# A change to a kernel

A Trainium2 kernel in Tile. Each change is traced through the code before it is run; then its result is given, and at the end why.

## The inputs

From the reference program:

~~~python
D_MODEL = 1024
BATCH = 1
SEQ = 1024
DEPTH = 1
RWKV_WIDTH = D_MODEL // 2
RWKV_HEAD = 64
RWKV_HEADS = RWKV_WIDTH // RWKV_HEAD
DECAY_RANK = 64
AAA_RANK = 64
GATE_RANK = 128
RWKV_SPLITS = (RWKV_WIDTH, 2 * RWKV_WIDTH, 3 * RWKV_WIDTH,
               3 * RWKV_WIDTH + DECAY_RANK, 3 * RWKV_WIDTH + DECAY_RANK + AAA_RANK)
N_RWKV_COLS = 3 * RWKV_WIDTH + DECAY_RANK + AAA_RANK + GATE_RANK
LNX_EPS = 64e-5
S5_WIDTH = D_MODEL // 2
S5_GROUP = 16
S5_GROUPS = S5_WIDTH // S5_GROUP
S5_STATE = 64
STEP_MIN = 1e-3
STEP_MAX = 1e-1
N_IN_COLS = N_RWKV_COLS + S5_WIDTH + 2 * D_MODEL
D_FF = 256 * ((8 * D_MODEL // 3 + 255) // 256)
CONV_WIDTH = 3
NORM_EPS = 1e-6
kernel_name = 'hybrid_rwkv7_s5_gated_merge_convffn'
~~~

The reference program's inputs, by name, type and shape:

~~~text
x: float32 [1, 1024, 1024]
norm_mix_pre: float32 [1, 1024]
norm_mix_post: float32 [1, 1024]
norm_ffn_pre: float32 [1, 1024]
norm_ffn_post: float32 [1, 1024]
w_in: float32 [1, 1024, 4352]
b_gate: float32 [1, 2048]
rwkv_shift_mu: float32 [1, 1792]
rwkv_w0: float32 [1, 512]
rwkv_w2: float32 [1, 64, 512]
rwkv_a0: float32 [1, 512]
rwkv_a2: float32 [1, 64, 512]
rwkv_g2: float32 [1, 128, 512]
rwkv_k_k: float32 [1, 512]
rwkv_k_a: float32 [1, 512]
rwkv_r_k: float32 [1, 8, 64]
rwkv_lnx_w: float32 [1, 512]
rwkv_lnx_b: float32 [1, 512]
s5_a_re: float32 [1, 32, 64]
s5_a_im: float32 [1, 32, 64]
s5_b_re: float32 [1, 32, 64, 16]
s5_b_im: float32 [1, 32, 64, 16]
s5_c_re: float32 [1, 32, 16, 64]
s5_c_im: float32 [1, 32, 16, 64]
s5_d: float32 [1, 512]
s5_log_step: float32 [1, 32]
s5_w_glu: float32 [1, 512, 512]
s5_b_glu: float32 [1, 512]
w_branch_rwkv: float32 [1, 512, 1024]
w_branch_s5: float32 [1, 512, 1024]
w_out: float32 [1, 1024, 1024]
ffn_w_up: float32 [1, 1024, 5632]
ffn_conv_w: float32 [1, 3, 5632]
ffn_conv_b: float32 [1, 5632]
ffn_w_down: float32 [1, 2816, 1024]
~~~

## The kernel

This version passes the check below. Parts that the changes do not touch are left out, as marked.

~~~python
import math
from contextlib import ExitStack
import numpy as np
import concourse.bass as bass
import concourse.tile as tile
from concourse import mybir
F32 = mybir.dt.float32
F32R = mybir.dt.float32r
I32 = mybir.dt.int32
AF = mybir.ActivationFunctionType
ALU = mybir.AluOpType
AX = mybir.AxisListType
PSUM = bass.MemoryType.PSUM
DRAM = bass.MemoryType.DRAM
D = 1024
T = 1024
# ... lines 17 to 20 left out
CDEC = math.exp(-0.5)
HALF = (slice(0, 64), slice(64, 128))
# ... lines 23 to 25 left out
VEC = {}
# ... lines 27 to 34 left out
CST = {}
# ... lines 36 to 59 left out
class Kern:
# ... lines 61 to 68 left out
    def nm(self, s):
        self.n += 1
        return f"{s}_{self.n}"
# ... lines 72 to 78 left out
        return self.ps.tile([128, 1024], F32, tag="mm", name=self.nm("mm"), bufs=2)
# ... lines 80 to 83 left out
        return self.ps.tile([128, 512], F32, tag="gm", name=self.nm("gm"), bufs=self.ngm)
    def rp(self, shape=(128, 512)):
        return self.ps.tile(list(shape), F32, tag="rp", name=self.nm("rp"), bufs=2)
    def chp(self, par=None):
        tag = "ch" if par is None else f"ch{par}"
        return self.ps.tile([128, 512], F32, tag=tag, name=self.nm("ch"), bufs=2)
    def cz(self):
        return [self.psx.tile([128, 512], F32, tag=f"cz{k}", name=self.nm("cz"), bufs=2) for k in range(2)]
    def chk(self):
        return self.psx.tile([128, 1024], F32, tag="chk", name=self.nm("chk"), bufs=2)
    def vec(self, name, i):
        o, _ = VEC[name]
        return self.vecs[:, o + i:o + i + 1]
    def cst(self, name):
        o, n = CST[name]
        return self.csts[:, o:o + n]
    def rsqrt(self, x, n, tag):
        nc = self.nc
        V = nc.vector
        y = self.small.tile([128, n], F32, tag=tag + "y", name=self.nm("rsy"), bufs=2)
        h = self.small.tile([128, n], F32, tag=tag + "h", name=self.nm("rsh"), bufs=2)
        yi = y.bitcast(I32)
        V.tensor_scalar(yi, x.bitcast(I32), 1, None, ALU.logical_shift_right)
        V.tensor_scalar(yi, yi, -1.0, float(0x5F3759DF), ALU.mult, ALU.add)
        for _ in range(3):
            V.tensor_tensor(h, y, y, ALU.mult)
            V.scalar_tensor_tensor(h, h, -0.5, x, ALU.mult, ALU.mult)
            V.scalar_tensor_tensor(y, h, 1.5, y, ALU.add, ALU.mult)
        return y
# ... lines 113 to 129 left out
    def mm3_steps(self, ps, w, wk, xh, xl):
        wh, wl = w
        n = len(xh)
        for k in range(n):
# ... lines 134 to 137 left out
            mm = self.nc.tensor.matmul
# ... lines 139 to 143 left out
        for _ in self.mm3_steps(*args):
            pass
    def drive(self, lanes):
        lanes = [[prio, gen, 0.0] for prio, gen in lanes]
        while lanes:
            for lane in lanes:
                prio, gen, ready = lane
                if self.fill and not self.pause and self.credit < 0:
                    continue
                if ready() if callable(ready) else ready <= self.now:
                    with self.tc.high_priority(prio):
                        r = next(gen, None)
                    if r is None:
                        lanes.remove(lane)
                    else:
                        self.now += r[0]
                        self.credit -= PACE * r[0] * (r[2] if len(r) > 2 else 1)
                        lane[2] = r[1] if callable(r[1]) else self.now + r[1]
                    break
            else:
                if not self.background():
                    t = [x[2] for x in lanes if not callable(x[2])]
                    assert t, "no lane can run"
                    self.now = min(t)
# ... lines 168 to 180 left out
    def split(self, hi, lo, x, eng=None):
        self.nc.scalar.copy(hi, x)
        (eng or self.nc.vector).tensor_tensor(lo, x, hi.bitcast(F32), ALU.subtract)
    def split_half(self, hi, lo, x, eng=None):
        self.nc.scalar.mul(hi, x, 0.5)
        self.nc.vector.scalar_tensor_tensor(lo, x, 0.5, hi.bitcast(F32), ALU.mult, ALU.subtract)
    def hsplit(self, x, k, hp, half=False, eng=None):
        hi = hp.tile([128, 512], F32R, tag=f"hh{k}", name=self.nm("hh"), bufs=1)
        lo = hp.tile([128, 512], F32R, tag=f"hl{k}", name=self.nm("hl"), bufs=1)
# ... lines 190 to 192 left out
        for tb in range(4):
# ... lines 194 to 199 left out
    def square_into(self, acc, x):
        sq = self.tm()
# ... lines 202 to 210 left out
        for tb in range(4):
            self.nc.tensor.matmul(bc[:, tb * 128:(tb + 1) * 128], y[:, tb:tb + 1].to_broadcast([128, 128]),
                                  self.cst("ident"), start=tb == 0, stop=True, skip_group_check=True)
    def setup(self):
# ... lines 215 to 236 left out
        self.ka_h = self.const.tile([128, n], F32, name="ka_h")
        self.ka_1 = self.const.tile([128, n], F32, name="ka_1")
        nc.vector.tensor_scalar(self.ka_h, self.vecs[:, o:o + n], 0.5, None, ALU.mult)
        nc.vector.tensor_scalar(self.ka_1, self.vecs[:, o:o + n], -0.5, 1.0, ALU.mult, ALU.add)
    def s5_setup(self):
        nc, V = self.nc, self.nc.vector
# ... lines 243 to 245 left out
        with self.tc.tile_pool(name="s5tmp", bufs=1) as pool:
# ... lines 247 to 365 left out
            ar = c.tile([128, 9, 32], F32, name="s5ar")
# ... lines 367 to 402 left out
    def s5_tables(self, b, d):
        nc, V, G, A = self.nc, self.nc.vector, self.nc.gpsimd, self.nc.scalar
        s, a = self.s5, self.a
        g8 = slice(b * 8, b * 8 + 8)
        mm = nc.tensor.matmul
# ... lines 408 to 410 left out
        def small():
# ... lines 412 to 439 left out
        V.tensor_tensor(cb[:, :, 1:9, :], cb[:, :, 1:9, :], ct2[:, :, 1:9, :], ALU.subtract)
        yield 0, T_TAB if b else T_TAB0
        wT = self.s5p.tile([128, 8, 3, 64], F32, tag="wT", name=self.nm("wT"))
        ps = self.chk().rearrange("p (g n) -> p g n", n=128)
        for g in range(8):
            nc.tensor.transpose(ps[:, g], w[:, g], self.cst("ident"))
        A.copy(wT[:, :, 0:2, :], ps.rearrange("p g (a n) -> p g a n", n=64))
        A.mul(wT[:, :, 2, :], ps[:, :, 0:64], -1.0)
        yield 1.0, 0
        kpad = self.s5p.tile([16, 8, 15, 16], F32, tag="kpad", name=self.nm("kpad"))
        G.memset(kpad[:, :, 0:7, :], 0.0)
        ps = self.chk().rearrange("p (g n) -> p g n", n=128)
        for g in range(8):
            mm(ps[0:16, g], bb[:, g, :], ca[:, g, 0:8, :], start=g % 4 == 0, stop=True, skip_group_check=True)
        A.copy(kpad[:, :, 7:15, :], ps[0:16].rearrange("p g (j c) -> p g j c", c=16))
        dg = self.s5p.tile([16, 8, 16], F32, tag="dg", name=self.nm("dg"))
        o, _ = CST["ident"]
        V.tensor_tensor(dg, self.csts[0:16, o:o + 16].unsqueeze(1).to_broadcast([16, 8, 16]),
                        s["d"][:, g8].unsqueeze(2).to_broadcast([16, 8, 16]), ALU.mult)
# ... lines 459 to 463 left out
        nrow = self.cst("nrow").unsqueeze(1).to_broadcast([128, 8, 128])
        def bc_n(x):
            return x[:, g8].unsqueeze(2).to_broadcast([128, 8, 128])
        V.tensor_tensor(ph, nrow, bc_n(s["fh"]), ALU.mult)
        V.tensor_scalar(cs, ph, MAGIC, -MAGIC, ALU.add, ALU.add)
        V.tensor_tensor(ph, ph, cs, ALU.subtract)
# ... lines 470 to 472 left out
        V.tensor_tensor(ph, ph, cs, ALU.subtract)
        A.activation(cs, ph, AF.Abs)
        A.activation(sn, ph, AF.Sin, scale=SIN_SCALE)
        A.activation(cs, cs, AF.Sin, bias=self.hpi, scale=-SIN_SCALE)
        d.update(ca=ca, cb=cb, cs=cs, sn=sn, toep=toep, wT=wT)
        yield 1.8, T_TRIG
    def s5_batch(self, b, d, ys):
        nc, V, G, A = self.nc, self.nc.vector, self.nc.gpsimd, self.nc.scalar
        s = self.s5
        mm = nc.tensor.matmul
# ... lines 483 to 485 left out
        G.memset(z[:, :, 0:1], 0.0)
        rot = self.t4(shape=(128, 8, 128))
        yield 0, T_US
        p1, p2 = (self.chk().rearrange("p (g n) -> p g n", n=128) for _ in range(2))
        for p, o in ((p1, 0), (p2, 1)):
            for g in range(8):
                mm(p[:, g], wT[:, g, o:o + 2, :], u8[:, g, :], start=g % 4 == 0, stop=True, skip_group_check=True)
        r2 = self.t4(shape=(128, 8, 128))
        V.tensor_tensor(rot, p1, cs, ALU.mult)
        V.tensor_tensor(r2, p2, sn, ALU.mult)
        V.tensor_tensor(rot, rot, r2, ALU.add)
        for g in range(8):
            gg = b * 8 + g
            V.tensor_tensor_scan(z[:, g, 1:128], s["rho"][:, gg:gg + 1].to_broadcast([128, 127]),
                                 rot[:, g, 0:127], 0.0, ALU.mult, ALU.add)
        V.tensor_tensor(rot, z, sn, ALU.mult)
        V.tensor_tensor(z, z, cs, ALU.mult)
        y8 = self.t4(shape=(128, 8, 128))
        yield 3.6, T_SCAN
        ps = self.chk().rearrange("p (g n) -> p g n", n=128)
        for g in range(8):
            mm(ps[:, g], toep[:, g], u8[:, g, :], start=g % 4 == 0, stop=False, skip_group_check=True)
            mm(ps[:, g], ca[:, g, 1:9, :], z[:, g, :], start=False, stop=False, skip_group_check=True)
            mm(ps[:, g], cb[:, g, 1:9, :], rot[:, g, :], start=False, stop=True, skip_group_check=True)
        A.copy(y8, ps)
        nc.sync.dma_start(ys.rearrange("j c g n -> (j c) g n"), y8)
# ... lines 512 to 634 stand in the diff
        mt = mt.rearrange("p u (q t) -> p u q t", t=32)
        xi = self.cst("xinit").rearrange("p (s t) -> p s t", t=32)
        for u in range(2):
            V.tensor_tensor(x[:, u], xi[:, :, 0:1].to_broadcast([128, 8, 32]), mt[:, u, 0:1].to_broadcast([128, 8, 32]), ALU.mult)
        V.tensor_tensor(x, x, xi.unsqueeze(1).to_broadcast([128, 2, 8, 32]), ALU.add)
        for q in range(1, 31):
            ns, m = q // 4 + 1, 31 - q
            tm = self.tg("tm", 1, (128, 256), pool=self.rka)
            tv = tm[:, :2 * ns * m].rearrange("p (u s t) -> p u s t", t=m, u=2)
            V.tensor_tensor(tv, x[:, :, 0:ns, q:q + 1].to_broadcast([128, 2, ns, m]),
                            mt[:, :, q:q + 1, q + 1:32].to_broadcast([128, 2, ns, m]), ALU.mult)
            V.tensor_tensor(x[:, :, 0:ns, q + 1:32], x[:, :, 0:ns, q + 1:32], tv, ALU.add)
        xds = self.dram.tile([32, 2, 8, 4, 32], F32, tag="xd", name=self.nm("xd"), bufs=2)
        for rr in range(4):
            nc.gpsimd.dma_start(xds.rearrange("p u s r t -> p (u s) r t")[:, :, rr],
                                x[32 * rr:32 * rr + 32].rearrange("p u s t -> p (u s) t"))
        for u in range(2):
            for blk in range(2):
                xd = xds[16 * blk:16 * blk + 16, u].rearrange("(c h) s r t -> h (s r) c t", h=2)
# ... lines 654 to 770 stand in the diff
            for w, (_, use) in zip(ws, jobs):
                ps = self.gmp()
                yield from self.mm3_steps(ps, w, 0, [h[0] for h in self.h[th]], [h[1] for h in self.h[th]])
                use(th, ps)
    def load_x(self, th, pool):
        xs = []
        for k in range(NK):
            x = pool.tile([128, 512], F32, name=self.nm("x"), tag="x", bufs=16)
            self.nc.sync.dma_start(x, self.a["x"][k * 128:k * 128 + 128, th * 512:th * 512 + 512])
            xs.append(x)
        return xs
    def norm(self, th, xs, pool):
# ... lines 783 to 785 left out
        for k in range(0, NK, 2):
            sq = [pool.tile([128, 512], F32, tag="sq", name=self.nm("sq"), bufs=4) for _ in range(2)]
            for i in range(2):
                nc.scalar.activation(sq[i], xs[k + i], AF.Square)
            nc.vector.tensor_tensor(sq[0], sq[0], sq[1], ALU.add)
            self.sumsq(ss, sq[0], k == 0)
# ... lines 792 to 797 left out
        nc.scalar.copy(rbc, bc)
        h = []
        for k in range(NK):
            nc.vector.scalar_tensor_tensor(xs[k], xs[k], self.vec("g_mix_pre", k), rbc, ALU.mult, ALU.mult)
            h.append(self.hsplit(xs[k], k, self.hp[th], eng=nc.gpsimd if k % 2 else nc.vector))
        self.h[th] = h
        yield 1.7, 5.0
    def shifted(self, ps, mt, th):
        V = self.nc.vector
        y = self.ev()
        mu = self.vec("mu", mt)
        self.nc.scalar.activation(y, ps, AF.Identity, scale=self.mu1[:, mt:mt + 1])
        V.scalar_tensor_tensor(y[:, 1:512], ps[:, 0:511], mu, y[:, 1:512], ALU.mult, ALU.add)
        if th == 0:
            V.tensor_copy(self.last[:, mt:mt + 1], ps[:, 511:512])
        else:
            V.scalar_tensor_tensor(y[:, 0:1], self.last[:, mt:mt + 1], mu, y[:, 0:1], ALU.mult, ALU.add)
        return y
    def shifted_into(self, xs, mt):
        nc = self.nc
        def use(th, ps):
            y = self.shifted(ps, mt, th)
            if mt == 12:
                nc.scalar.activation(y[0:64], y[0:64], AF.Tanh)
            else:
                nc.scalar.activation(y, y, AF.Tanh, scale=0.5)
                nc.gpsimd.tensor_scalar(y, y, 1.0, 0.5, ALU.add, ALU.mult)
            xs.append((self.lx(), self.lx()))
            self.split(*xs[-1], y)
        return use
    def lowrank(self, xs, js):
        nc = self.nc
        for j, hb, dst in js:
            w = self.load_w(self.a["w_lr"][j])
            for th in range(2):
                for p in range(4):
                    ps = self.gmp()
                    yield from self.mm3_steps(ps, w, p, [xs[th][0]], [xs[th][1]])
                    t = self.ev()
                    if hb is None:
                        nc.scalar.copy(t, ps)
                    else:
                        nc.scalar.activation(t, ps, AF.Tanh, bias=self.hb[hb][:, p:p + 1], scale=0.5)
                    if dst is self.TZ:
                        nc.gpsimd.tensor_scalar(t, t, 1.0, 1.0, ALU.add, ALU.mult)
                    nc.sync.dma_start(dst[p][:, th * 512:th * 512 + 512], t)
    def rkv(self, p):
        for mt in (4 + p, p, 8 + p):
# ... lines 846 to 878 left out
        for th in range(2):
# ... lines 880 to 911 left out
        ps = self.gmp()
        yield from self.mm3_steps(ps, w, 0, [x[0] for x in xs], [x[1] for x in xs])
        t3 = t.rearrange("p (n j) -> p n j", j=8)
        nc.scalar.activation(t, ps, AF.Tanh, bias=self.hb["b_glu"][:, m:m + 1], scale=0.5)
# ... lines 916 to 921 left out
        ps = self.gmp()
        yield from self.mm3_steps(ps, w, 0, [b[0] for b in br], [b[1] for b in br])
# ... lines 924 to 932 left out
    def merge(self, mg):
# ... lines 934 to 947 left out
        first = []
        for i in range(NK + MGAP):
            if i < NK:
                first.append(self.hp[1].tile([128, 512], F32, tag=f"h{'lh'[i // 4]}{i % 4}", name=self.nm("hl"), bufs=1))
# ... lines 952 to 968 left out
    def merge_s5(self, first):
# ... lines 970 to 980 left out
        for m in range(NK):
# ... lines 982 to 986 left out
            first.append(self.early.tile([128, 512], F32, tag=f"ex{m}", name=self.nm("e"), bufs=1))
# ... lines 988 to 1003 left out
    def post_norm(self, src, ss, th, gain, resid, store, squares=None):
        nc = self.nc
        o = slice(th * 512, th * 512 + 512)
        xs, sq = [], []
# ... lines 1008 to 1029 left out
    def outproj(self, th, mg, mx):
        nc, hp = self.nc, self.hp[th]
        for m in range(NK):
# ... lines 1033 to 1038 left out
            sq = hp.tile([128, 512], F32, tag=f"hh{m}", name=self.nm("sq"), bufs=1)
# ... lines 1040 to 1060 left out
                y = self.y1[k] = self.y1p.tile([128, 512], F32, tag=f"y1{k}", name=self.nm("y1"), bufs=1)
# ... lines 1062 to 1068 left out
    def prep_t(self, j):
        V = self.nc.vector
# ... lines 1071 to 1075 left out
        for n in range(4):
# ... lines 1077 to 1080 left out
            hi, lo = [self.topp.tile([128, 512], F32R, tag=f"{c}{n}{j}", name=self.nm("t"), bufs=1) for c in "hl"]
# ... lines 1082 to 1087 left out
        nc.scalar.activation(y, ps, AF.Identity, bias=self.vec("cb", i), scale=self.vec("cw2", i))
# ... lines 1089 to 1098 left out
        ps = self.gmp()
        yield from self.mm3_steps(ps, w, 0, [h[0] for h in self.h[th]], [h[1] for h in self.h[th]])
# ... lines 1101 to 1112 left out
    def fast_weights(self, i, a1):
        nc, V, hp = self.nc, self.nc.vector, self.hp[1]
        L, R = slice(0, 512), slice(512, 1024)
# ... lines 1116 to 1135 left out
    def product(self, ps, w, xs, first):
        (wh, wl), o = w
        mm = self.nc.tensor.matmul
# ... lines 1139 to 1143 left out
    def fast_up(self, begun):
        V, A = self.nc.vector, self.nc.scalar
# ... lines 1146 to 1166 left out
        def first(i, d):
# ... lines 1168 to 1205 left out
    def down(self, dq0, dqf, dqt, dqa, dqs, dqb):
        nc, V, A = self.nc, self.nc.vector, self.nc.scalar
        mm = nc.tensor.matmul
# ... lines 1209 to 1243 left out
        def p1(g):
# ... lines 1245 to 1284 left out
        def product(prep, ps, first, evict, between=lambda g: None):
# ... lines 1286 to 1298 left out
        def squares(th, x):
            sq = dqa.tile([128, 512], F32, tag="sq", name=self.nm("sq"), bufs=4)
# ... lines 1301 to 1377 left out
    def build(self):
        tc, nc = self.tc, self.nc
        with tc.tile_pool(name="const", bufs=1) as self.const, tc.tile_pool(name="small", bufs=1) as self.small, \
                tc.tile_pool(name="dram", bufs=1, space=DRAM) as self.dram:
# ... lines 1382 to 1395 left out
            with tc.manual_schedule(engines={mybir.EngineType.PE}), \
                    tc.tile_pool(name="pad", bufs=1, side="right") as pad:
                self.nc.gpsimd.memset(pad.tile([128, 8], F32, name="pad"), 0.0)
                with tc.tile_pool(name="hp0", bufs=1, side="right") as hp0, \
                        tc.tile_pool(name="hp1", bufs=1, side="right") as hp1, ExitStack() as tops:
                    self.hp = (hp0, hp1)
                    with ExitStack() as low:
# ... lines 1403 to 1408 left out
                        with tc.tile_pool(name="work2", bufs=NT2B) as self.work:
                            self.mix_out(mx)
                        self.early_stack.close()
                        self.topp = tops.enter_context(tc.tile_pool(name="topp", bufs=1, side="right"))
                        self.y1p = low.enter_context(tc.tile_pool(name="y1p", bufs=1))
                        self.work = low.enter_context(tc.tile_pool(name="work3", bufs=NT2C))
                        self.y1, self.T = [None] * NK, [[] for _ in range(4)]
                        self.fill, self.fill_prio = [self.first_units(0)], 0
                        self.drive([(HP2, self.mid_norms(1, mx))])
                        self.drain()
                        for j, _ in enumerate(self.parts(self.first_units(1), 4)):
# ... lines 1420 to 1424 left out
                    with tc.tile_pool(name="upz", bufs=1) as upz, tc.tile_pool(name="ups", bufs=1) as ups, \
                            tc.tile_pool(name="upr", bufs=1) as upr, tc.tile_pool(name="upy", bufs=1) as upy:
                        self.up = dict(zg=upz, zv=upz, h0=upz, s=ups, h1=ups, l1=ups, h2=ups, l2=ups, r1=upr, r2=upr,
                                       l0=upr, y=upy)
                        self.fast_up(begun)
                with ExitStack() as st:
                    def pool(n, **k):
                        return st.enter_context(tc.tile_pool(name=n, bufs=1, **k))
# ... lines 1433 to 1436 left out
    def parts(self, gen, n):
        for i, _ in enumerate(gen):
            if i % (16 * NFIRST // n) == 0:
                yield
    def mix_out(self, mx):
        mg = []
        merge = self.merge_rk(self.first, mg)
        with self.tc.high_priority(HPW):
            next(merge)
        self.fill += [merge, self.outproj(1, mg, mx)]
        self.drive([(HP2, self.mid_norms(0, self.mx0))])
        self.drain()
    def front_half(self):
# ... lines 1450 to 1452 left out
        self.pause, self.fill_prio, self.acc = False, HPW, {}
        self.mark, self.chained = False, False
        self.s5_in_done, self.stored, self.mixed_in, self.open = -1, None, False, 0
        with tc.tile_pool(name="lxp", bufs=4) as self.lxp, tc.tile_pool(name="s5c", bufs=1) as self.s5c, \
                tc.tile_pool(name="u8p", bufs=1) as u8p, tc.tile_pool(name="eva", bufs=NEVA) as self.evp, \
                tc.tile_pool(name="psx", bufs=1, space=PSUM) as self.psx:
            self.ps, self.ngm = self.psx, 4
            self.u8 = [u8p.tile([128, 8, 128], F32, name=f"u8_{b}") for b in range(4)]
            with tc.tile_pool(name="xp", bufs=1) as xp:
                with tc.high_priority(HPN):
# ... lines 1463 to 1467 left out
                    for _ in self.norm(0, xs[0], xp):
                        pass
                    xs.append(self.load_x(1, xp))
                self.fill = [self.s5_in(xp), self.mix_in()] + [self.gate_tiles(m) for m in range(14)] + [
                    self.merge_loads(), self.gate_tiles(14, 15)]
                self.outs, self.yr = 0, []
                self.drive([(HPN, self.norm(1, xs[1], xp))])
                self.drain(lambda: self.stored == 3)
                with tc.high_priority(HP):
                    self.s5_setup()
            with tc.tile_pool(name="s5p", bufs=1) as self.s5p:
                self.s5d = [{} for _ in range(4)]
                self.tabs = self.s5_done = -1
                self.drive([(HP, self.s5_lane()), (HP, self.tab_lane())])
                self.drain(lambda: self.mixed_in and not self.open)
        self.early_stack = ExitStack()
        self.rka = self.early_stack.enter_context(tc.tile_pool(name="rka", bufs=1, side="right"))
        with tc.tile_pool(name="rk", bufs=1) as self.rk, tc.tile_pool(name="evb", bufs=NEV) as self.evp, \
# ... lines 1486 to 1496 stand in the diff
            yield 0, lambda: self.s5_in_done >= b and self.tabs >= b
            yield from self.s5_batch(b, self.s5d[b], self.YU[b])
            self.s5_done = b
    def tab_lane(self):
        for b in range(4):
            yield 0, lambda: self.s5_done >= b - 2
            yield from self.s5_tables(b, self.s5d[b])
# ... lines 1504 to 1544 stand in the diff
NEVA = 4
T_KN, T_BK, T_GR, T_INV, T_LV, T_CH = 5.0, 6.0, 2.5, 41.0, 1.0, 0.8
T_NT, T_LN, T_LE = 1.5, 18.0, 11.0
T_X = 8.0
T_N0, T_RS, T_N1, T_N2, T_N4, T_N5, T_N3 = 2.5, 4.0, 2.2, 5.0, 1.6, 40.0, 2.0
NET = 5
MGAP = 1
PACE, CREDIT = 0.8, 2.0
NLD = 10
NWH = 4
# ... lines 1555 to 1569 left out
HP, HP2 = 100000, 200000
# ... lines 1571 to 1573 left out
_INS = ("x", "w_in", "vec", "cst", "w_lr", "w_glu", "w_br", "w_out", "w_up", "w_down",
        "s5_a", "s5_ls", "s5_b", "s5_c", "s5_d")
def _layout(i):
# ... lines 1577 to 1587 left out
    vec = {"g_mix_pre": f["norm_mix_pre"], "g_mix_post": f["norm_mix_post"], "g_ffn_pre": f["norm_ffn_pre"],
           "g_ffn_post": f["norm_ffn_post"], "b_gate": f["b_gate"], "mu": f["rwkv_shift_mu"], "w0": f["rwkv_w0"],
           "a0": f["rwkv_a0"], "k_k": f["rwkv_k_k"], "k_a": f["rwkv_k_a"], "r_k": f["rwkv_r_k"].reshape(-1),
           "lnx_w": f["rwkv_lnx_w"], "lnx_b": f["rwkv_lnx_b"], "b_glu": f["s5_b_glu"],
           "cw0": f["ffn_conv_w"][0], "cw1": f["ffn_conv_w"][1], "cw2": f["ffn_conv_w"][2], "cb": f["ffn_conv_b"]}
    vec = np.concatenate([vec[n].reshape(-1, 128).T for n in VEC], axis=1)
# ... lines 1594 to 1597 left out
    return {
        "x": np.ascontiguousarray(f["x"].T), "w_in": tiles(f["w_in"]), "vec": np.ascontiguousarray(vec),
        "cst": _constants(), "w_lr": lr, "w_glu": tiles(f["s5_w_glu"]),
# ... lines 1601 to 1608 left out
def kernel(**inputs):
    import concourse.bacc as _bacc
    from concourse.bass_utils import run_bass_kernel_spmd as _run
# ... lines 1612 to 1623 left out
~~~

## The check

Each version is built for the chip and then run in the instruction-level simulator with its race detector on. The run must end, and the outputs must be finite and agree with the reference within bounds. A version can fail by a data race, a semaphore race, a deadlock, NaN or inf, wrong values, a read of memory that it has not written, or a refusal by the build. The simulator fills memory that was never written with NaN and refuses most reads of bytes that still belong to an earlier tile. Tile gives a tile its slot at its first write; tiles of one tag take their slots in the order in which the code first writes them, while other ready work may be reordered; a deadlock over slots is found when the kernel is built. The race detector takes semaphore waits and drains, with what follows from them, as order. Queue order serves between TensorE's matmuls and transposes, except in the row-tile case below; on another engine it does not order a compute instruction's write after an earlier compute instruction's read, whatever the distance. It also counts as data races, when nothing orders them, two engines on one PSUM bank and 32-partition quadrant, reads included; two matmuls from different row tiles of one tiling mode into one bank and quadrant; and two Pool instructions in which different Q7 cores both read or both write the same 16 partitions, the cores being counted from each operand's start partition. A wait on an engine's compute instruction covers its earlier compute instructions. Most reads of SBUF or PSUM bytes last written under another tensor's name are refused, padding included.

## Change 1, to the kernel above

~~~diff
--- before.py
+++ after.py
@@ -512,123 +512,129 @@
         yield 5.4, 0
     def rwkv_setup(self):
         nc = self.nc
-        self.S = [self.rk.tile([128, 2, 64], F32, name=f"S{g}") for g in range(2)]
-        for g in range(2):
-            nc.gpsimd.memset(self.S[g], 0.0)
+        self.S = self.rk.tile([128, 4, 64], F32, name="S")
+        nc.gpsimd.memset(self.S, 0.0)
         self.rkb = self.rk.tile([128, 4, 128], F32, name="rkb")
         for p in range(4):
             nc.vector.tensor_scalar(self.rkb[:, p], self.cst("ones_bd"), self.vec("r_k", p), None, ALU.mult)
     def tg(self, tag, bufs, shape=(128, 512), dt=F32, pool=None):
         return (pool or self.rk).tile(list(shape), dt, tag=tag, name=self.nm(tag), bufs=bufs)
     def rwkv_tiles(self, d, g, th):
-        d.update(g=g, th=th)
         pool = self.rk if g else self.rka
         d["ar"] = self.tg("ar", 1, (128, 2, 8, 128), pool=pool)
-        d["bk"] = self.tg("bk", 1, (128, 2, 8, 128), pool=self.rka)
+        d["bk"] = self.tg(f"bk{g}", 1, (128, 2, 8, 128), pool=self.rka)
         d["gr"] = self.tg("gr", 1, (128, 2, 8, 2, 128), pool=pool)
-        d["v"] = {}
-        d["pt"] = self.tg("pt", 2, (128, 8, 2))
+        d["V"] = self.tg(f"V{g}", 1, (128, 8, 2, 64))
         d["md"] = self.dram.tile([2, 2, 16, 32, 32], F32, tag="md", name=self.nm("md"), bufs=3)
         d["bv"] = self.dram.tile([2, 128, 512], F32, tag="bv", name=self.nm("bv"), bufs=3)
-    def rwkv_front(self, d, u):
+    def rwkv_front(self, d, g, th, pt):
         nc, V, G, A = self.nc, self.nc.vector, self.nc.gpsimd, self.nc.scalar
         mm = nc.tensor.matmul
-        o = slice(d["th"] * 512, d["th"] * 512 + 512)
-        p = 2 * d["g"] + u
-        ar, bk = d["ar"][:, u], d["bk"][:, u]
-        ar0, ar1, bk0, bk1 = ar[:, :, 0:64], ar[:, :, 64:128], bk[:, :, 0:64], bk[:, :, 64:128]
-        gf = d["gr"][:, u].rearrange("p c h t -> p (c h t)")
-        kk, yb, pe = gf[:, 0:512], gf[:, 512:1024], gf[:, 1024:1544].rearrange("p (c t) -> p c t", t=65)
+        o = slice(th * 512, th * 512 + 512)
+        ident = self.cst("ident")
         def c64(x):
             return x.rearrange("p (c t) -> p c t", t=64)
         def ld(src):
             t = self.tg("ld", NLD)
             nc.sync.dma_start(t, src[:, o])
             return t
-        k, ta, tz = (ld(x) for x in (self.RKV[4 + p], self.TA[p], self.TZ[p]))
-        G.tensor_scalar(bk1, c64(ta), self.ka_h[:, p:p + 1], self.ka_1[:, p:p + 1], ALU.mult, ALU.add)
-        G.tensor_tensor(bk1, bk1, c64(k), ALU.mult)
-        A.activation(kk, k, AF.Square, scale=self.vec("k_k", p))
+        L = []
+        for u in range(2):
+            p = 2 * g + u
+            ar, bk = d["ar"][:, u], d["bk"][:, u]
+            gf = d["gr"][:, u].rearrange("p c h t -> p (c h t)")
+            e = dict(p=p, ar=ar, bk=bk, ar0=ar[:, :, 0:64], ar1=ar[:, :, 64:128], bk0=bk[:, :, 0:64], bk1=bk[:, :, 64:128],
+                     kk=gf[:, 0:512], yb=gf[:, 512:1024], pe=gf[:, 1024:1544].rearrange("p (c t) -> p c t", t=65))
+            L.append(e)
+            e["k"], e["ta"], e["tz"] = (ld(x) for x in (self.RKV[4 + p], self.TA[p], self.TZ[p]))
+            G.tensor_scalar(e["bk1"], c64(e["ta"]), self.ka_h[:, p:p + 1], self.ka_1[:, p:p + 1], ALU.mult, ALU.add)
+            G.tensor_tensor(e["bk1"], e["bk1"], c64(e["k"]), ALU.mult)
+            A.activation(e["kk"], e["k"], AF.Square, scale=self.vec("k_k", p))
         yield 0, T_LD
-        st = self.rp((128, 4, 2))
-        for tb in range(4):
-            mm(st[:, tb], kk[:, tb * 128:(tb + 1) * 128], self.cst("ones_bd")[:, 0:128:64], start=tb == 0, stop=True,
-               skip_group_check=True)
-        y = self.small.tile([128, 8], F32, tag="sv", name=self.nm("sv"), bufs=2)
-        V.tensor_scalar(y, st.rearrange("p a b -> p (a b)"), 1e-24, None, ALU.max)
-        V.reciprocal(y, y)
-        V.tensor_tensor_scan(tz, self.cst("smask"), tz, 0.0, ALU.mult, ALU.add)
-        G.memset(pe[:, :, 0:1], 1.0)
-        A.activation(pe[:, :, 1:65], c64(tz), AF.Exp, scale=-0.5 * CDEC)
-        A.activation(tz, tz, AF.Exp, scale=0.5 * CDEC)
-        A.copy(d["pt"][:, :, u], pe[:, :, 64])
-        V.scalar_tensor_tensor(bk0, c64(ta), 1.0, c64(k), ALU.add, ALU.mult)
-        V.scalar_tensor_tensor(ar0, c64(k), self.vec("k_k", p), pe[:, :, 0:64], ALU.mult, ALU.mult)
-        V.scalar_tensor_tensor(bk0, bk0, self.vec("k_k", p), c64(tz), ALU.mult, ALU.mult)
-        r = ld(self.RKV[p])
-        yield 0.9, T_KN, 1.5
-        kb = self.rp()
-        A.copy(c64(yb), y.unsqueeze(2).to_broadcast([128, 8, 64]))
-        for tb in range(4):
-            nc.tensor.transpose(kb[:, tb * 128:(tb + 1) * 128], yb[:, tb * 128:(tb + 1) * 128], self.cst("ident"))
-        V.scalar_tensor_tensor(bk0, bk0, -0.5, c64(kb), ALU.mult, ALU.mult)
-        G.tensor_tensor(ar1, c64(r), pe[:, :, 1:65], ALU.mult)
-        G.tensor_tensor(c64(r), c64(r), bk1, ALU.mult)
-        G.tensor_tensor(bk1, bk1, c64(tz), ALU.mult)
-        v = ld(self.RKV[8 + p])
-        yield 0.5, T_BK
+        for e in L:
+            e["st"] = self.rp((128, 4, 2))
+            for tb in range(4):
+                mm(e["st"][:, tb], e["kk"][:, tb * 128:(tb + 1) * 128], self.cst("ones_bd")[:, 0:128:64], start=tb == 0,
+                   stop=True, skip_group_check=True)
+        for u, e in enumerate(L):
+            p, tz = e["p"], e["tz"]
+            y = self.small.tile([128, 8], F32, tag="sv", name=self.nm("sv"), bufs=2)
+            V.tensor_scalar(y, e["st"].rearrange("p a b -> p (a b)"), 1e-24, None, ALU.max)
+            V.reciprocal(y, y)
+            V.tensor_tensor_scan(tz, self.cst("smask"), tz, 0.0, ALU.mult, ALU.add)
+            G.memset(e["pe"][:, :, 0:1], 1.0)
+            A.activation(e["pe"][:, :, 1:65], c64(tz), AF.Exp, scale=-0.5 * CDEC)
+            A.activation(tz, tz, AF.Exp, scale=0.5 * CDEC)
+            A.copy(c64(e["yb"]), y.unsqueeze(2).to_broadcast([128, 8, 64]))
+            A.copy(pt[:, :, p], e["pe"][:, :, 64])
+            V.scalar_tensor_tensor(e["bk0"], c64(e["ta"]), 1.0, c64(e["k"]), ALU.add, ALU.mult)
+            V.scalar_tensor_tensor(e["ar0"], c64(e["k"]), self.vec("k_k", p), e["pe"][:, :, 0:64], ALU.mult, ALU.mult)
+            V.scalar_tensor_tensor(e["bk0"], e["bk0"], self.vec("k_k", p), c64(tz), ALU.mult, ALU.mult)
+            e["r"] = ld(self.RKV[p])
+        yield 0.6, T_KN, 1.5
+        for e in L:
+            e["kb"] = self.rp()
+            for tb in range(4):
+                nc.tensor.transpose(e["kb"][:, tb * 128:(tb + 1) * 128], e["yb"][:, tb * 128:(tb + 1) * 128], ident)
+        for e in L:
+            r, tz = e["r"], e["tz"]
+            V.scalar_tensor_tensor(e["bk0"], e["bk0"], -0.5, c64(e["kb"]), ALU.mult, ALU.mult)
+            G.tensor_tensor(e["ar1"], c64(r), e["pe"][:, :, 1:65], ALU.mult)
+            G.tensor_tensor(c64(r), c64(r), e["bk1"], ALU.mult)
+            G.tensor_tensor(e["bk1"], e["bk1"], c64(tz), ALU.mult)
+            e["v"] = ld(self.RKV[8 + e["p"]])
+        yield 0.9, T_BK
         gm = self.cst("gmask").unsqueeze(1).to_broadcast([128, 4, 128])
-        for q in range(2):
-            ps = [self.rp((128, 4, 128)) for h in range(2)]
-            for c in range(4 * q, 4 * q + 4):
-                for k in range(2):
-                    for h, sl in enumerate(HALF):
-                        mm(ps[h][HALF[h ^ k], c % 4], bk[sl, c, 64 * k:64 * k + 64], ar[sl, c], start=c % 4 == 0,
-                           stop=True, skip_group_check=True)
-            for h in range(2):
-                V.tensor_tensor(d["gr"][:, u, 4 * q:4 * q + 4, h], ps[h], gm, ALU.mult)
-            yield 1.8, T_GR
-        for blk in range(2):
-            for h in range(2):
-                o = 64 * h + 32 * blk
-                nc.gpsimd.dma_start(d["md"][u, blk].rearrange("(c h) q t -> h q c t", h=2)[h],
-                                    d["gr"][o:o + 32, u, :, h, 32 * blk:32 * blk + 32])
-        pb = self.rp()
-        mm(pb, self.rkb[:, p], r, start=True, stop=True)
-        V.tensor_tensor(r, pb, v, ALU.mult)
-        nc.gpsimd.dma_start(d["bv"][u], r)
-        d["v"][u] = v
-        yield 0.55, 1.5
+        for u, e in enumerate(L):
+            bk, ar = e["bk"], e["ar"]
+            for q in range(2):
+                ps = [x.rearrange("p (c t) -> p c t", t=128) for x in self.cz()]
+                for c in range(4 * q, 4 * q + 4):
+                    for k in range(2):
+                        for h, sl in enumerate(HALF):
+                            mm(ps[h][HALF[h ^ k], c % 4], bk[sl, c, 64 * k:64 * k + 64], ar[sl, c], start=c % 4 == 0,
+                               stop=True, skip_group_check=True)
+                for h in range(2):
+                    V.tensor_tensor(d["gr"][:, u, 4 * q:4 * q + 4, h], ps[h], gm, ALU.mult)
+            if u:
+                for f in L:
+                    f["pb"] = self.rp()
+                    mm(f["pb"], self.rkb[:, f["p"]], f["r"], start=True, stop=True)
+            for blk in range(2):
+                for h in range(2):
+                    q = 64 * h + 32 * blk
+                    nc.gpsimd.dma_start(d["md"][u, blk].rearrange("(c h) q t -> h q c t", h=2)[h],
+                                        d["gr"][q:q + 32, u, :, h, 32 * blk:32 * blk + 32])
+            yield (2.2, T_GR) if u == 0 else (4.0, T_NT)
+        for u, e in enumerate(L):
+            V.tensor_tensor(e["r"], e["pb"], e["v"], ALU.mult)
+            nc.gpsimd.dma_start(d["bv"][u], e["r"])
+        d["v"] = [e["v"] for e in L]
     def rwkv_nat(self, d):
-        nc, A = self.nc, self.nc.scalar
-        mm = nc.tensor.matmul
+        A = self.nc.scalar
+        mm = self.nc.tensor.matmul
         ident = self.cst("ident")
-        d["bkn"] = self.tg("bkn", 1, (128, 2, 8, 2, 64))
-        d["V"] = self.tg("V", 1, (128, 8, 2, 64))
+        nat = [[x.rearrange("p (c t) -> p c t", t=64) for x in self.cz()] for u in range(2)]
+        pv = [self.rp((128, 8, 64)) for u in range(2)]
         for u in range(2):
-            ps = [self.rp((128, 8, 64)) for h in range(2)]
             for c in range(8):
                 for k in range(2):
                     for h, sl in enumerate(HALF):
-                        mm(ps[h][HALF[h ^ k], c], d["bk"][sl, u, c, 64 * k:64 * k + 64], ident[sl, sl], start=c == 0,
+                        mm(nat[u][h][HALF[h ^ k], c], d["bk"][sl, u, c, 64 * k:64 * k + 64], ident[sl, sl], start=c == 0,
                            stop=True, skip_group_check=True)
-            for h in range(2):
-                A.copy(d["bkn"][:, u, :, h], ps[h])
-            yield 1.0, T_NT
-            ps = self.rp((128, 8, 64))
-            v = d["v"][u]
             for c in range(8):
                 for h, sl in enumerate(HALF):
-                    mm(ps[HALF[1 - h], c], v[sl, 64 * c:64 * c + 64], ident[sl, sl], start=c == 0, stop=True,
+                    mm(pv[u][HALF[1 - h], c], d["v"][u][sl, 64 * c:64 * c + 64], ident[sl, sl], start=c == 0, stop=True,
                        skip_group_check=True)
-            A.copy(d["V"][:, :, u], ps)
-            if u:
-                d["xz"] = self.tg("ld", NLD).rearrange("p (u c t) -> p u c t", u=2, t=32)
-                A.copy(d["xz"][:, :, 0, 0:1], ps[:, 0:2, 0:1])
-            yield 1.0, 0.8
+        d["bkn"] = d["bk"].rearrange("p u c (h i) -> p u c h i", h=2)
+        for u in range(2):
+            for h in range(2):
+                A.copy(d["bkn"][:, u, :, h], nat[u][h])
+            A.copy(d["V"][:, :, u], pv[u])
+        return pv[1]
     def rwkv_inv(self, d):
         nc, V, A = self.nc, self.nc.vector, self.nc.scalar
-        mt = self.tg("mt", 1, (128, 2, 1024), pool=self.rka)
+        mt = self.tg("mt", 1, (128, 2, 1024))
         x = self.tg("x", 1, (128, 2, 8, 32), pool=self.rka)
         for rr in range(4):
             nc.gpsimd.dma_start(mt[32 * rr:32 * rr + 32], d["md"].rearrange("u b c q t -> (b c) u (q t)"))
@@ -654,117 +660,125 @@
                 for h in range(2):
                     o = 64 * h + 32 * blk
                     nc.gpsimd.dma_start(d["gr"][o:o + 32, u, :, h, 32 * blk:32 * blk + 32], xd[h])
-    def rwkv_level(self, d):
+    def rwkv_level(self, ds, tie):
         A, V = self.nc.scalar, self.nc.vector
         mm = self.nc.tensor.matmul
-        gr = d["gr"]
-        p = [x.rearrange("p (k c t) -> p k c t", k=2, t=32) for x in self.cz()]
-        xz = d["xz"]
+        P = [[x.rearrange("p (k c t) -> p k c t", k=2, t=32) for x in y] for y in (self.cz(), (self.rp(), self.rp()))]
         lo, hi = (slice(0, 32), slice(64, 96)), (slice(32, 64), slice(96, 128))
-        for u in range(2):
-            for h in range(2):
-                V.transpose(xz[lo[h], u], gr[lo[h], u, :, h, 0:32])
-        self.chain_v(d, 0)
-        yield 0.7, T_LT
+        Z = [self.tg("ld", NLD).rearrange("p (u c t) -> p u c t", u=2, t=32) for _ in ds]
+        for d, xz in zip(ds, Z):
+            A.copy(xz[:, :, 0, 0:1], tie[:, 0:2, 0:1])
+            for u in range(2):
+                for h in range(2):
+                    V.transpose(xz[lo[h], u], d["gr"][lo[h], u, :, h, 0:32])
+        self.chain_v(ds, 0)
+        yield 1.0, T_LT
         kw = dict(stop=True, skip_group_check=True)
-        for u in range(2):
-            for c in range(8):
+        for d, p, xz in zip(ds, P, Z):
+            for u in range(2):
+                for c in range(8):
+                    for h in range(2):
+                        mm(p[u][hi[h], 0, c], d["gr"][lo[h], u, c, h, 32:64], xz[lo[h], u, c], start=c == 0, **kw)
+        for p, xz in zip(P, Z):
+            for u in range(2):
                 for h in range(2):
-                    mm(p[u][hi[h], 0, c], gr[lo[h], u, c, h, 32:64], xz[lo[h], u, c], start=c == 0, **kw)
-            for h in range(2):
-                A.copy(xz[hi[h], u], p[u][hi[h], 0])
-            yield 0.6, 0.3, 2.5
-        yield 0, T_LV
-        for u in range(2):
-            for c in range(8):
+                    A.copy(xz[hi[h], u], p[u][hi[h], 0])
+        yield 1.6, T_LV
+        for d, p, xz in zip(ds, P, Z):
+            for u in range(2):
+                for c in range(8):
+                    for h in range(2):
+                        mm(p[u][lo[h], 1, c], xz[hi[h], u, c], d["gr"][hi[h], u, c, h, 32:64], start=c == 0, **kw)
+        for d, p in zip(ds, P):
+            for u in range(2):
                 for h in range(2):
-                    mm(p[u][lo[h], 1, c], xz[hi[h], u, c], gr[hi[h], u, c, h, 32:64], start=c == 0, **kw)
-            for h in range(2):
-                A.copy(gr[lo[h], u, :, h, 32:64], p[u][lo[h], 1])
-            yield 0.6, 0.3, 2.5
-        yield 0, T_LV
-    def chain_v(self, d, c):
+                    A.copy(d["gr"][lo[h], u, :, h, 32:64], p[u][lo[h], 1])
+        yield 1.6, T_LV
+    def chain_v(self, ds, c):
         mm = self.nc.tensor.matmul
-        V, gr, bkn = d["V"], d["gr"], d["bkn"]
-        z = d["z", c] = [x.rearrange("p (n u i) -> p n u i", n=4, i=64) for x in self.cz()]
+        z = self.z[c] = [x.rearrange("p (n j i) -> p n j i", j=4, i=64) for x in self.cz()]
         kw = dict(stop=True, skip_group_check=True)
-        for u in range(2):
-            for h, own in enumerate(HALF):
-                sl = HALF[1 - h]
-                mm(z[0][own, 0, u], gr[sl, u, c, h, 0:64], V[sl, c, u], start=u == 0, **kw)
-                mm(z[1][sl, 0, u], gr[sl, u, c, h, 64:128], V[sl, c, u], start=u == 0, **kw)
-            for h, own in enumerate(HALF):
-                sl = HALF[1 - h]
-                mm(z[0][own, 1, u], bkn[sl, u, c, h], V[sl, c, u], start=False, **kw)
-    def rwkv_chain(self, d):
+        for g, d in enumerate(ds):
+            V, gr, bkn = d["V"], d["gr"], d["bkn"]
+            for u in range(2):
+                j = 2 * g + u
+                for h, own in enumerate(HALF):
+                    sl = HALF[1 - h]
+                    mm(z[0][own, 0, j], gr[sl, u, c, h, 0:64], V[sl, c, u], start=j == 0, **kw)
+                    mm(z[1][sl, 0, j], gr[sl, u, c, h, 64:128], V[sl, c, u], start=j == 0, **kw)
+                for h, own in enumerate(HALF):
+                    sl = HALF[1 - h]
+                    mm(z[0][own, 1, j], bkn[sl, u, c, h], V[sl, c, u], start=False, **kw)
+    def rwkv_chain(self, ds, pt):
         nc, V, A = self.nc, self.nc.vector, self.nc.scalar
         mm = nc.tensor.matmul
-        S, pt, gr, ar, bkn = self.S[d["g"]], d["pt"], d["gr"], d["ar"], d["bkn"]
-        d["yn"] = self.tg("yn", 1, (128, 4, 2, 2, 64))
+        S = self.S
+        self.yn = self.tg("mt", 1, (128, 2, 1024)).rearrange("p g (c u h i) -> p g c u h i", c=4, u=2, h=2)
         kw = dict(start=False, stop=True, skip_group_check=True)
+        J = [(2 * g + u, u, d) for g, d in enumerate(ds) for u in range(2)]
         for c in range(8):
-            z = d.pop(("z", c))
-            for u in range(2):
-                for k in range(2):
+            z = self.z.pop(c)
+            for j, u, d in J:
+                for k in (1, 0):
                     for h, sl in enumerate(HALF):
-                        mm(z[k][HALF[h ^ k], 0, u], ar[sl, u, c, 64 * k:64 * k + 64], S[sl, u], **kw)
-            p1 = self.small.tile([128, 2, 64], F32, tag="p1", name=self.nm("p1"), bufs=1)
+                        mm(z[k][HALF[h ^ k], 0, j], d["ar"][sl, u, c, 64 * k:64 * k + 64], S[sl, j], **kw)
+            p1 = self.small.tile([128, 4, 64], F32, tag="p1", name=self.nm("p1"), bufs=1)
             A.copy(p1, z[0][:, 0])
-            spt = self.small.tile([128, 2, 64], F32, tag="spt", name=self.nm("spt"), bufs=1)
-            for u in range(2):
-                A.mul(spt[:, u], S[:, u], pt[:, c, u:u + 1])
-            yield 0.6, T_CH, 2.0
-            for u in range(2):
+            yield 0.85, T_CH, 1.4
+            for j, u, d in J:
                 for h, sl in enumerate(HALF):
-                    mm(z[0][sl, 2, u], gr[sl, u, c, h, 0:64], p1[sl, u], **kw)
-            U = self.small.tile([128, 2, 64], F32, tag="U", name=self.nm("U"), bufs=1)
-            V.tensor_copy(U, z[0][:, 2])
+                    mm(z[1][sl, 1, j], d["gr"][sl, u, c, h, 0:64], p1[sl, j], **kw)
+            U = self.small.tile([128, 4, 64], F32, tag="U", name=self.nm("U"), bufs=1)
+            V.tensor_copy(U, z[1][:, 1])
             if c < 7:
-                self.chain_v(d, c + 1)
-            yield 1.0, T_CH
-            for u in range(2):
+                self.chain_v(ds, c + 1)
+            yield 1.5, T_CH
+            for j, u, d in J:
                 for h, sl in enumerate(HALF):
-                    mm(z[0][sl, 1, u], bkn[sl, u, c, h], U[sl, u], **kw)
+                    mm(z[0][sl, 1, j], d["bkn"][sl, u, c, h], U[sl, j], **kw)
+            for j, u, d in J:
                 for h, sl in enumerate(HALF):
-                    mm(z[1][HALF[1 - h], 0, u], gr[sl, u, c, h, 64:128], U[sl, u], **kw)
-            for u in range(2):
-                V.scalar_tensor_tensor(S[:, u], z[0][:, 1, u], pt[:, c, u:u + 1], spt[:, u], ALU.mult, ALU.add)
+                    mm(z[1][HALF[1 - h], 0, j], d["gr"][sl, u, c, h, 64:128], U[sl, j], **kw)
+            V.tensor_tensor(S, S, z[0][:, 1], ALU.add)
+            V.tensor_tensor(S, S, pt[:, c].unsqueeze(2).to_broadcast([128, 4, 64]), ALU.mult)
             o = 64 * (c % 2)
             for h in range(2):
-                A.copy(d["yn"][o:o + 64, c // 2, :, h], z[1][HALF[1 - h], 0])
-            yield 0.6, T_CH, 2.0
-    def rwkv_out(self, d, latency):
-        th = d["th"]
+                A.copy(self.yn[o:o + 64, :, c // 2, :, h], z[1][HALF[1 - h], 0].rearrange("p (g u) i -> p g u i", u=2))
+            yield 0.85, T_CH, 1.4
+    def rwkv_out(self, ds, th, latency):
         nc, V, G, A = self.nc, self.nc.vector, self.nc.gpsimd, self.nc.scalar
         o = slice(th * 512, th * 512 + 512)
-        yn = d["yn"].rearrange("p c u h i -> p (c u h) i")
-        mean = self.small.tile([128, 16], F32, tag="lm", name=self.nm("lm"), bufs=2)
-        V.tensor_reduce(mean, yn, AX.X, ALU.add)
-        V.tensor_scalar(mean, mean, 1.0 / 64, None, ALU.mult)
-        V.tensor_tensor(yn, yn, mean.unsqueeze(2).to_broadcast([128, 16, 64]), ALU.subtract)
-        var = self.small.tile([128, 16], F32, tag="lv", name=self.nm("lv"), bufs=2)
-        for j in range(2):
-            sq = self.tg("ld", NLD, (128, 8, 64))
-            A.activation(sq, yn[:, 8 * j:8 * j + 8], AF.Square)
-            V.tensor_reduce(var[:, 8 * j:8 * j + 8], sq, AX.X, ALU.add)
-        V.tensor_scalar(var, var, 1.0 / 64, 64e-5, ALU.mult, ALU.add)
-        y = self.rsqrt(var, 16, "or")
-        V.tensor_tensor(yn, yn, y.unsqueeze(2).to_broadcast([128, 16, 64]), ALU.mult)
+        for g in range(2):
+            yn = self.yn[:, g].rearrange("p c u h i -> p (c u h) i")
+            mean = self.small.tile([128, 16], F32, tag="lm", name=self.nm("lm"), bufs=2)
+            V.tensor_reduce(mean, yn, AX.X, ALU.add)
+            V.tensor_scalar(mean, mean, 1.0 / 64, None, ALU.mult)
+            V.tensor_tensor(yn, yn, mean.unsqueeze(2).to_broadcast([128, 16, 64]), ALU.subtract)
+            var = self.small.tile([128, 16], F32, tag="lv", name=self.nm("lv"), bufs=2)
+            for j in range(2):
+                sq = self.tg("ld", NLD, (128, 8, 64))
+                A.activation(sq, yn[:, 8 * j:8 * j + 8], AF.Square)
+                V.tensor_reduce(var[:, 8 * j:8 * j + 8], sq, AX.X, ALU.add)
+            V.tensor_scalar(var, var, 1.0 / 64, 64e-5, ALU.mult, ALU.add)
+            y = self.rsqrt(var, 16, "or")
+            V.tensor_tensor(yn, yn, y.unsqueeze(2).to_broadcast([128, 16, 64]), ALU.mult)
         yield 0, latency
-        for u in range(2):
-            p = 2 * d["g"] + u
-            ps = self.rp((128, 4, 128))
-            for c in range(4):
-                nc.tensor.transpose(ps[:, c], d["yn"][:, c, u], self.cst("ident"))
-            y1 = self.tg("ld", NLD)
-            A.activation(y1, ps.rearrange("p c t -> p (c t)"), AF.Identity, bias=self.vec("lnx_b", p),
-                         scale=self.vec("lnx_w", p))
-            for src, op in ((d["bv"][u], ALU.add), (self.TG[p][:, o], ALU.mult)):
-                t = self.tg("ld", NLD)
-                nc.sync.dma_start(t, src)
-                V.tensor_tensor(y1, y1, t, op)
-            nc.sync.dma_start(self.YR[p][:, o], y1)
-            yield 0.5, 0
+        for g, d in enumerate(ds):
+            ps = [self.rp((128, 4, 128)) for u in range(2)]
+            for u in range(2):
+                for c in range(4):
+                    nc.tensor.transpose(ps[u][:, c], self.yn[:, g, c, u], self.cst("ident"))
+            for u in range(2):
+                p = 2 * g + u
+                y1 = self.tg("ld", NLD)
+                A.activation(y1, ps[u].rearrange("p c t -> p (c t)"), AF.Identity, bias=self.vec("lnx_b", p),
+                             scale=self.vec("lnx_w", p))
+                for src, op in ((d["bv"][u], ALU.add), (self.TG[p][:, o], ALU.mult)):
+                    t = self.tg("ld", NLD)
+                    nc.sync.dma_start(t, src)
+                    V.tensor_tensor(y1, y1, t, op)
+                nc.sync.dma_start(self.YR[p][:, o], y1)
+            yield 1.0, 2.5
     def inproj(self, *jobs):
         ws = [self.load_w(self.a["w_in"][mt]) for mt, _ in jobs]
         for th in range(2):
@@ -1486,11 +1500,11 @@
                 tc.tile_pool(name="psy", bufs=1, space=PSUM) as self.psx:
             self.ps, self.ngm = self.psx, 2
             self.rwkv_setup()
-            self.ds = [{} for _ in range(4)]
-            self.nat = self.prep = self.chains = -1
-            self.fronts = 0
+            self.ds = [[{}, {}], [{}, {}]]
+            self.fronts, self.preps, self.chains, self.outs, self.z = 0, 0, 0, 0, {}
+            self.pts = [self.tg("pt", 2, (128, 8, 4)) for th in range(2)]
             mg, self.mx0 = [], []
-            self.drive([(HP, self.prep_lane(0)), (HP, self.prep_lane(1)), (HP2, self.chain_lane()), (HP2, self.out_lane(mg))])
+            self.drive([(HP, self.prep_lane()), (HP2, self.chain_lane()), (HP2, self.out_lane(mg))])
             self.drain(lambda: self.mark)
     def s5_lane(self):
         for b in range(4):
@@ -1504,41 +1518,42 @@
             if b < 2:
                 self.s5_load(b + 2)
             self.tabs = b
-    def prep_lane(self, u):
-        for i, d in enumerate(self.ds):
-            yield 0, lambda: self.nat >= i - 1
-            if not d:
-                self.rwkv_tiles(d, i % 2, i // 2)
-            yield from self.rwkv_front(d, u)
-            self.fronts += 1
-            if u:
-                yield 0, lambda: self.fronts == 2 * i + 2
+    def prep_lane(self):
+        for th in range(2):
+            yield 0, lambda: self.chains >= th
+            for g in range(2):
+                d = self.ds[th][g]
+                self.rwkv_tiles(d, g, th)
+                yield from self.rwkv_front(d, g, th, self.pts[th])
                 with self.tc.high_priority(HPW):
                     self.rwkv_inv(d)
-                yield 0, T_INV
-                self.prep = i
+                self.fronts += 1
+                if g:
+                    yield 0, T_INV
+                    self.preps += 1
     def chain_lane(self):
-        for i, d in enumerate(self.ds):
-            yield 0, lambda: self.prep >= i
-            yield from self.rwkv_nat(d)
-            self.nat = i
-            if i == 3:
+        for th in range(2):
+            ds = self.ds[th]
+            yield 0, lambda: self.fronts >= 2 * th + 1
+            self.rwkv_nat(ds[0])
+            yield 2.0, lambda: self.preps > th
+            tie = self.rwkv_nat(ds[1])
+            yield 2.0, T_NT
+            yield from self.rwkv_level(ds, tie)
+            yield 0, lambda: self.outs >= 2 * th
+            yield from self.rwkv_chain(ds, self.pts[th])
+            if th:
                 self.early_stack.close()
                 self.early = self.early_stack.enter_context(self.tc.tile_pool(name="early", bufs=1, side="right"))
-                self.first = []
+                self.first, self.chained = [], True
                 self.fill.append(self.merge_s5(self.first))
-            yield from self.rwkv_level(d)
-            yield 0, lambda: self.outs >= i
-            yield from self.rwkv_chain(d)
-            if i == 3:
-                self.pause, self.chained = False, True
-            self.chains = i
+            self.chains += 1
     def out_lane(self, mg):
-        for i, d in enumerate(self.ds):
-            yield 0, lambda: self.chains >= i
-            yield from self.rwkv_out(d, T_LN if i < 3 else T_LE)
-            self.outs += 1
-            if i == 1:
+        for th in range(2):
+            yield 0, lambda: self.chains > th
+            yield from self.rwkv_out(self.ds[th], th, T_LE if th else T_LN)
+            self.outs += 2
+            if th == 0:
                 self.fill += [self.merge(mg), self.outproj(0, mg, self.mx0)]
 T_US, T_TAB0, T_TAB, T_TRIG, T_SCAN = 5.0, 20.0, 20.0, 12.0, 13.0
 T_LD, T_LT = 9.0, 4.0
~~~

### Trace

1. The diff, hunk by hunk.
- `rwkv_setup`: one `S` of [128,4,64].
- `rwkv_tiles`: tags `bk{g}` (pool `rka`) and `V{g}`; `pt` moves out.
- `rwkv_front`: both `u` in one generator; Gram banks come from `cz()`; two `pb` tiles on `rp`.
- `rwkv_nat`: no yields; two `cz()` calls, two `pv` on `rp`; `bkn` is a view of `bk`; returns `pv[1]`.
- `rwkv_inv`: `mt` moves to pool `rk`.
- `rwkv_level`: both groups; `P` is `cz()` plus two `rp`; `Z` on `ld`, first written from `tie`.
- `chain_v`, `rwkv_chain`: banks laid out n=2, j=4; U goes to `z[1][:,1]`; new `S` update; `yn` takes tag `mt`.
- `rwkv_out`: loop over `g`.
- `front_half` and lanes: `pts`, one prep lane, new counters, `early_stack.close()` after the chain, `self.pause = False` dropped.

2. Trace order for th=0. `drive` walks prep, chain, out. Prep runs front g0, `inv(d0)`, `fronts=1`, tiles g1 and the first loads of front g1 before its next yield, `yield 0, T_LD`. Chain is then ready and prep waits 9.0, so `nat(d0)` is traced before step 2 of front g1. `nat(d1)` needs `preps > 0`, which follows `inv(d1)`. Prep for th=1 needs `chains >= 1`; `rwkv_chain` for th=1 needs `outs >= 2`. Each counter is raised by a lane that can run, so "no lane can run" is not hit.

3. Do the `ld` slots (NLD=10) run out? Front g0 takes k,ta,tz ×2 (6), r ×2 (8), v ×2 (10). k and ta die in step 2, tz in step 3, r at the `bv` DMA, v in `nat(d0)`. Front g1's six loads reuse slots freed by g0's steps 2 and 3; its r loads can take g0's r (freed after `pb`), its v loads g0's v, freed by `nat(d0)` matmuls that stand earlier in PE order. `Z` makes 2 more after `nat(d1)` frees v. In `rwkv_out` at most y1, t, t are live beside th=1's ten; th=1's front frees k, ta, tz as it goes. Trace order matters there: th=1's six loads come first, then four `sq`, each freed by its own reduce. Later r,r of th=1 and y1,t,t fit once k, ta are dead. The peak is th=1 g0 in its last steps (r,r,v,v) or tz,tz,r,r plus three: 7 of 10.

4. `rp` (2 slots). Sequence in front: st0, st1, kb0, kb1, pb0, pb1. st is freed by `V.tensor_scalar(y, ...)`, kb by the `bk0` update, pb by `V.tensor_tensor(e["r"], e["pb"], e["v"])`, traced only after `yield (4.0, T_NT)`. Can another lane take `rp` during that yield? For th=1, `rwkv_out` can: transposes into two `ps` tiles, needing the slots pb0, pb1 hold. The readers of pb are traced later but are Vector instructions depending only on pb and v; only PE is named in `manual_schedule`, and other ready work may be reordered. The release comes without any later PE instruction, so no cycle. The same holds for st and kb, whose readers are traced before their yields.

5. `tie` is the tight case. `nat(d1)` writes pv0, pv1, both slots. `tie = pv[1]` is read again in `rwkv_level` by `A.copy(xz[:, :, 0, 0:1], tie[:, 0:2, 0:1])`. Between them stands `yield 2.0, T_NT`. Prep is blocked on `chains` (th=0) or finished (th=1). For th=1 `rwkv_out` of th=0 is traced long before, since two fronts and T_INV=41 exceed T_LN=18. `P[1]`'s `rp` tiles are first written after these copies. The copies need `ld` slots, which are free by step 3. `tie` is fully written: h=0 and h=1 cover both partition halves, c=0..7.

6. `cz` (2 slots per tag). In `rwkv_level`, `P[0]` is created first, but `chain_v(ds, 0)` writes z[0] first: slot A; `P[0]` takes slot B and is freed by the last `A.copy` into `gr`. In the chain, z[c+1] is written while z[c] lives: two tiles. z[c+2] is traced in trip c+1, after all readers of z[c]. `nat` holds nat[0] and nat[1], both slots, freed by Scalar copies that need only earlier matmuls. `nat(d0)` lies before front g1's Gram step. Prep th=1 starts after the chain, so it never meets live z tiles. Banks: gm 2, rp 2, cz 4 = 8.

7. Written-bits. z[0]: `start=j == 0` is true for both h at j=0, on partitions 0–63 and 64–127, disjoint quadrants. The Trainium skill, "PSUM — Partial Sum Buffer", states that such a start clears the bits of the whole bank on the written quadrants only, and that a clear bit means overwrite. So `z[0][own,1,j]` overwrites then accumulates with U, and `z[1][sl,1,j]` finds clear bits and overwrites with U's product. Columns: 2×4×64 = 512, one bank. `z[1][:,0]` gathers V, S and U terms as before; no start intervenes.

8. Bank conflicts between engines. `A.copy(p1, z[0][:,0])` then PE writes z[1]; `V.tensor_copy(U, z[1][:,1])` then PE writes both banks after U; Vector reads z[0], Scalar reads z[1]. Tile serialises same-bank pairs of two engines within a tile.

9. Row tiles into one bank and quadrant. State matmuls: for k=1, row tile h writes `z[1][HALF[h^1]]`; for k=0, `z[0][HALF[h]]`. z[1] partitions 64–127 receive row tile 0–63 there, then row tile 64–127 in `mm(z[1][sl, 1, j], gr[sl...], p1[sl, j])`, then row tile 0–63 again in the last group. Is each switch ordered? First switch: p1 is copied from z[0] after the last k=0 matmul, and with `for k in (1, 0)` that matmul follows every k=1 matmul, j=3 included; a wait on an instruction covers the earlier ones, and the U-product matmul waits on p1. Second switch: the last group waits on U, copied after all U-product matmuls. `chain_v` writes z[0][own] from row tile `sl` and the state matmul writes it from row tile `own`: for c+1, S is updated from a later matmul than `chain_v(c+1)`, and the state matmul waits on S. For c=0, the level matmuls wait on xz copies; the second level group waits on Scalar copies of matmuls issued after `chain_v`, which orders it. z[1] in `chain_v` is written at `sl` from row tile `sl`, same chain of waits. In `nat`, nat[u][h] and each half of pv see one row tile.

10. `bkn` aliasing `bk`. Copies overwrite `bk[:,u,:,64h:64h+64]` after matmuls that read `bk[sl,u]`; same tile, so the write-after-read is tracked. Shape: nat[u][h] is [128,8,64], matching. Gram reads of `bk` come earlier. `bk0`, `bk1` live to the chain's end, `rka` closes only after the th=1 chain, and th=1's fronts start after chain 0.

11. Tag `mt` (1 slot): mt(d0), mt(d1), yn(0), mt(th1 d0). The last needs yn(0) freed by the transposes in `rwkv_out`. Front g0's yields before `inv` sum to 9+5+6+2.5+1.5 = 24 plus costs, against T_LN=18, so the transposes are traced first or nearly; they do not depend on `inv`. `yn` is filled: c//2 0..3, both partition halves, g, u, h.

12. Values. Old S = z·pt + S·pt; new S = (S+z)·pt, equal. `pt[:, :, p]` is written for p=0..3 before the chain. The `yn` copy splits j into (g u) as j=2g+u, with 4 dims on the output. `pause` starts False; its setters are not printed.

13. Space. `rka` gains a second `bk`, loses `mt` (8 KiB each); `rk` gains `mt` 8 and V 4, loses `bkn` 8 and `yn` 4. Net change near zero.

14. Forecast. No fault was followed to a failure. The riskiest new access is `mm(z[1][sl, 1, j], ...)` from another row tile into z[1], closed by `for k in (1, 0)` with the wait on p1. Slot deadlock on `rp` (step 4) is the remaining risk. A pass is expected.

Verdict before the run: it passes the check (chance of passing: 72 in 100).

### Result

The version passed the check.

## Why change 1 passed

A near version failed with a data race:

~~~text
PsumBankConflict: PSUM bank conflict (core 0): PE WRITE(cz_782_4017) and the earlier PE WRITE(cz_782_4017) both use PSUM bank 6, partitions 0-31, and nothing orders them: the earlier instruction is PE instruction #1997 and engine PE is only synchronized with PE instructions through #1995. PSUM collision: two Tensor Engine matmuls from different row tiles (stationary operands at SBUF partitions 64 and 0, tiling mode 64x64) write the same PSUM bank quadrant (partitions 0-63 and 0-63) without ordering. The PE array runs different row tiles of one tiling mode concurrently; on trn2 this is NRT error 1004 (PSUM_COLLISION) at 4 or more fp32 columns per matmul and silently wrong sums at 1-2 columns. [cut]
~~~

From that version to this one:

~~~diff
--- before.py
+++ after.py
@@ -720,5 +720,5 @@
             z = self.z.pop(c)
             for j, u, d in J:
-                for k in range(2):
+                for k in (1, 0):
                     for h, sl in enumerate(HALF):
                         mm(z[k][HALF[h ^ k], 0, j], d["ar"][sl, u, c, 64 * k:64 * k + 64], S[sl, j], **kw)
~~~

The most fragile place is the bank `z[1]` in `rwkv_chain`. The change moves U's product into it: `mm(z[1][sl, 1, j], d["gr"][sl, u, c, h, 0:64], p1[sl, j])` writes partitions 0-63 from the row tile at partition 0, while the k=1 state matmul writes `z[1][HALF[h ^ k]]`, so partitions 0-63 from the row tile at 64. The check exempts such pairs from queue order, and the Trainium skill, "PSUM — Partial Sum Buffer", leaves their synchronisation to software. The product waits on `p1`, whose copy reads only `z[0][:, 0]` and so waits for the last k=0 matmul.

With `range(2)`, j=3 ends on two k=0 matmuls, then two k=1 matmuls. The message fits: synchronised through #1995, earlier write #1997, two later, "partitions 64 and 0" onto partitions 0-63. #1997 is then likely k=1, h=1, j=3, and the later write likely the first product matmul.

With `(1, 0)` the group ends on k=0, and a wait on an instruction covers its earlier ones, so every k=1 write is ordered. The kernel before the change had `range(2)` too; there the product went to `z[0][sl, 2, u]`, whose k=0 writers use the same row tile, and `z[1]` was next written behind the wait on U. Message and skill page agree; behaviour on the chip is not run.

The trace in hindsight. Step 9 decided it, and the near version's conflict confirms the pair and the line.

Step 2 stands: `outs >= 2 * th` is 2 for th=1, and `self.outs += 2` in `out_lane` raises it. Step 3 is false in "The peak is ... 7 of 10": by step 2's own order front g1's six loads are traced before `rwkv_nat(ds[0])` reads front g0's two `v` tiles, so eight are live there, which still fits in ten.

The result settles the `rp`, `ld` and `mt` slot doubts. Step 12 (`pause`) rested on left-out lines.

To carry over. When a change moves a matmul's output into a PSUM bank and quadrant that another row tile has just written, find the PE instruction that its operand's wait actually covers, and check that the other row tile's last write is issued no later than that instruction.
